# FFN tail and phase hand-over: early norms and transposes of tiles 0 and 1, early first weights for the next phase, reordered PLE prologue

A Trainium2 kernel in Tile, reviewed for correctness before it was run.

## The reference

~~~python
import jax, jax.numpy as jnp
from jax import lax
import numpy as np
D_MODEL = 1024
BATCH = 1
SEQ = 512
DEPTH = 2
HEAD_DIM = 64
HG_HEADS = 4
HG_WIDTH = HG_HEADS * HEAD_DIM
HG_CHUNK = 64
ATT_HEADS = 8
ATT_KV_HEADS = 2
ATT_WIDTH = ATT_HEADS * HEAD_DIM
ATT_KV_WIDTH = ATT_KV_HEADS * HEAD_DIM
WINDOW = 128
ROPE_THETA = 10000.0
SG_GROUPS = 4
SG_WIDTH = SG_GROUPS * HEAD_DIM
SG_CHUNK = 128
MIX_WIDTH = HG_WIDTH + ATT_WIDTH + SG_WIDTH
IN_SPLITS = (HG_WIDTH, HG_WIDTH, HG_WIDTH, HG_WIDTH,
             ATT_WIDTH, ATT_KV_WIDTH, ATT_KV_WIDTH,
             SG_WIDTH, SG_WIDTH)
IN_WIDTH = sum(IN_SPLITS)
D_FF = 2816
PLE_DIM = 256
N_NORMS = 8
EPS = 1e-6
MASK_VALUE = -1e30
LB_FLOOR = 1e-30
kernel_name = "hybrid_hgrn2_swa_sink_sgu_macaron"
def rmsnorm(x, g):
    xf = x.astype(jnp.float32)
    y = xf * lax.rsqrt(jnp.mean(xf * xf, axis=-1, keepdims=True) + EPS)
    return (y * g.astype(jnp.float32)).astype(x.dtype)
def layernorm(x, g):
    xf = x.astype(jnp.float32)
    mu = jnp.mean(xf, axis=-1, keepdims=True)
    xc = xf - mu
    y = xc * lax.rsqrt(jnp.mean(xc * xc, axis=-1, keepdims=True) + EPS)
    return (y * g.astype(jnp.float32)).astype(x.dtype)
def swiglu(x, w_gu, w_down):
    gate, up = jnp.split(x @ w_gu, 2, axis=-1)
    return (jax.nn.silu(gate) * up) @ w_down
def rope(x, pos):
    half = x.shape[-1] // 2
    inv = ROPE_THETA ** (-jnp.arange(half, dtype=jnp.float32) / half)
    ang = pos.astype(jnp.float32)[..., None] * inv
    cos = jnp.cos(ang)[:, :, None, :]
    sin = jnp.sin(ang)[:, :, None, :]
    xf = x.astype(jnp.float32)
    x1, x2 = xf[..., :half], xf[..., half:]
    return jnp.concatenate([x1 * cos - x2 * sin, x2 * cos + x1 * sin], axis=-1).astype(x.dtype)
def hgrn2(q, f_raw, i, lb):
    B, S, _ = q.shape
    C = HG_CHUNK
    n = S // C
    q = q.astype(jnp.float32)
    v = i.astype(jnp.float32)
    lb = lb.astype(jnp.float32)
    logf = jnp.logaddexp(jnp.log(jnp.maximum(lb, LB_FLOOR)),
                         jnp.log1p(-lb) + jax.nn.log_sigmoid(f_raw.astype(jnp.float32)))
    k = -jnp.expm1(logf)
    def heads(t):
        return t.reshape(B, n, C, HG_HEADS, HEAD_DIM).transpose(1, 0, 3, 2, 4)
    causal = jnp.tril(jnp.ones((C, C), dtype=bool))[:, :, None]
    def step(state, inp):
        qc, kc, vc, lc = inp
        b = jnp.cumsum(lc, axis=2)
        o_inter = jnp.einsum('bhcd,bhde->bhce', qc * jnp.exp(b), state)
        diff = b[:, :, :, None, :] - b[:, :, None, :, :]
        dec = jnp.where(causal, jnp.exp(jnp.where(causal, diff, 0.0)), 0.0)
        att = jnp.einsum('bhid,bhjd,bhijd->bhij', qc, kc, dec)
        o_intra = jnp.einsum('bhij,bhje->bhie', att, vc)
        b_last = b[:, :, -1:, :]
        new_state = (jnp.exp(b_last[:, :, 0, :])[..., None] * state
                     + jnp.einsum('bhcd,bhce->bhde', kc * jnp.exp(b_last - b), vc))
        return new_state, o_inter + o_intra
    s0 = jnp.zeros((B, HG_HEADS, HEAD_DIM, HEAD_DIM), jnp.float32)
    _, o = lax.scan(step, s0, (heads(q), heads(k), heads(v), heads(logf)))
    return o.transpose(1, 0, 3, 2, 4).reshape(B, S, HG_HEADS, HEAD_DIM)
def swa_sink_attention(q, k, v, sinks, pos):
    B, S, _ = q.shape
    G = ATT_HEADS // ATT_KV_HEADS
    nb = S // WINDOW
    q = rope(q.reshape(B, S, ATT_HEADS, HEAD_DIM), pos)
    k = rope(k.reshape(B, S, ATT_KV_HEADS, HEAD_DIM), pos)
    v = v.reshape(B, S, ATT_KV_HEADS, HEAD_DIM)
    qb = q.reshape(B, nb, WINDOW, ATT_KV_HEADS, G, HEAD_DIM)
    def with_prev(t):
        t = t.reshape(B, nb, WINDOW, ATT_KV_HEADS, HEAD_DIM)
        prev = jnp.concatenate([jnp.zeros_like(t[:, :1]), t[:, :-1]], axis=1)
        return jnp.concatenate([prev, t], axis=2)
    kk, vv = with_prev(k), with_prev(v)
    s = jnp.einsum('bnqkgd,bnskd->bnkgqs', qb, kk).astype(jnp.float32) * (HEAD_DIM ** -0.5)
    qi = jnp.arange(WINDOW)[:, None]
    sj = jnp.arange(2 * WINDOW)[None, :]
    rel = qi + WINDOW - sj
    band = (rel >= 0) & (rel < WINDOW)
    exists = (jnp.arange(nb)[:, None, None] * WINDOW + sj[None] - WINDOW) >= 0
    mask = (band[None] & exists)[None, :, None, None]
    s = jnp.where(mask, s, MASK_VALUE)
    sink = sinks.astype(jnp.float32).reshape(1, 1, ATT_KV_HEADS, G, 1, 1)
    m = jnp.maximum(jnp.max(s, axis=-1, keepdims=True), sink)
    pr = jnp.where(mask, jnp.exp(s - m), 0.0)
    denom = jnp.sum(pr, axis=-1, keepdims=True) + jnp.exp(sink - m)
    o = jnp.einsum('bnkgqs,bnskd->bnqkgd', (pr / denom).astype(v.dtype), vv)
    return o.reshape(B, S, ATT_WIDTH)
def spatial_gating(u, v, ln_g, w_s, b_s):
    B, S, _ = u.shape
    nc = S // SG_CHUNK
    u = jax.nn.gelu(u)
    v = layernorm(jax.nn.gelu(v), ln_g)
    vg = v.reshape(B, nc, SG_CHUNK, SG_GROUPS, HEAD_DIM)
    w = w_s * jnp.tril(jnp.ones((SG_CHUNK, SG_CHUNK), w_s.dtype))
    mix = jnp.einsum('gts,bnsgd->bntgd', w, vg) + b_s.T[:, :, None]
    return (u.reshape(B, nc, SG_CHUNK, SG_GROUPS, HEAD_DIM) * mix).reshape(B, S, SG_WIDTH)
def hybrid_layer(h, p_i, pos, lb, norm_g, w_in, w_out, ffn1_gu, ffn1_down, ffn2_gu, ffn2_down,
                 hg_norm_g, sinks, sg_ln_g, sg_w, sg_b, ple_proj, ple_gate):
    B, S, _ = h.shape
    h = h + 0.5 * rmsnorm(swiglu(rmsnorm(h, norm_g[0]), ffn1_gu, ffn1_down), norm_g[1])
    z = rmsnorm(h, norm_g[2]) @ w_in
    idx = [int(c) for c in np.cumsum(IN_SPLITS)[:-1]]
    hq, hf, hi, hg, aq, ak, av, su, sv = jnp.split(z, idx, axis=-1)
    o_a = hgrn2(hq, hf, hi, lb)
    o_a = rmsnorm(o_a, hg_norm_g) * jax.nn.sigmoid(hg.astype(jnp.float32).reshape(B, S, HG_HEADS, HEAD_DIM))
    o_a = o_a.reshape(B, S, HG_WIDTH).astype(h.dtype)
    o_b = swa_sink_attention(aq, ak, av, sinks, pos).astype(h.dtype)
    o_c = spatial_gating(su, sv, sg_ln_g, sg_w, sg_b).astype(h.dtype)
    mixed = jnp.concatenate([o_a, o_b, o_c], axis=-1) @ w_out
    h = h + rmsnorm(mixed, norm_g[3])
    h = h + 0.5 * rmsnorm(swiglu(rmsnorm(h, norm_g[4]), ffn2_gu, ffn2_down), norm_g[5])
    gate = jax.nn.sigmoid(rmsnorm(h, norm_g[6]) @ ple_gate)
    h = h + rmsnorm((p_i @ ple_proj) * gate, norm_g[7])
    return h
def setup_inputs(seed: int = 0) -> dict:
    key = jax.random.key(seed)
    ks = jax.random.split(key, 20)
    def nrm(k, shape, scale):
        return jax.random.normal(k, shape, jnp.float32) * scale
    x = nrm(ks[0], (BATCH, SEQ, D_MODEL), 1.0)
    p = nrm(ks[1], (DEPTH, BATCH, SEQ, PLE_DIM), 1.0)
    positions = (jnp.arange(SEQ, dtype=jnp.int32)[None, :]
                 + jax.random.randint(ks[2], (BATCH, 1), 0, 1024, dtype=jnp.int32))
    return {
        "x": x,
        "p": p,
        "positions": positions,
        "norm_gains": 1.0 + nrm(ks[3], (DEPTH, N_NORMS, D_MODEL), 0.05),
        "w_in": nrm(ks[4], (DEPTH, D_MODEL, IN_WIDTH), D_MODEL ** -0.5),
        "w_out": nrm(ks[5], (DEPTH, MIX_WIDTH, D_MODEL), MIX_WIDTH ** -0.5),
        "ffn1_gate_up": nrm(ks[6], (DEPTH, D_MODEL, 2 * D_FF), D_MODEL ** -0.5),
        "ffn1_down": nrm(ks[7], (DEPTH, D_FF, D_MODEL), D_FF ** -0.5),
        "ffn2_gate_up": nrm(ks[8], (DEPTH, D_MODEL, 2 * D_FF), D_MODEL ** -0.5),
        "ffn2_down": nrm(ks[9], (DEPTH, D_FF, D_MODEL), D_FF ** -0.5),
        "hgrn_lb_logits": nrm(ks[10], (DEPTH, HG_WIDTH), 0.5),
        "hgrn_norm_gain": 1.0 + nrm(ks[11], (DEPTH, HEAD_DIM), 0.05),
        "attn_sinks": nrm(ks[12], (DEPTH, ATT_HEADS), 0.5),
        "sg_ln_gain": 1.0 + nrm(ks[13], (DEPTH, SG_WIDTH), 0.05),
        "sg_spatial_w": nrm(ks[14], (DEPTH, SG_GROUPS, SG_CHUNK, SG_CHUNK), SG_CHUNK ** -0.5),
        "sg_spatial_b": 1.0 + nrm(ks[15], (DEPTH, SG_GROUPS, SG_CHUNK), 0.1),
        "ple_proj": nrm(ks[16], (DEPTH, PLE_DIM, D_MODEL), PLE_DIM ** -0.5),
        "ple_gate": nrm(ks[17], (DEPTH, D_MODEL, D_MODEL), D_MODEL ** -0.5),
    }
def reference(x, p, positions, norm_gains, w_in, w_out, ffn1_gate_up, ffn1_down, ffn2_gate_up,
              ffn2_down, hgrn_lb_logits, hgrn_norm_gain, attn_sinks, sg_ln_gain, sg_spatial_w,
              sg_spatial_b, ple_proj, ple_gate):
    probs = jax.nn.softmax(hgrn_lb_logits.astype(jnp.float32), axis=0)
    lower_bounds = jnp.cumsum(probs, axis=0) - probs[0]
    h = x
    for l in range(DEPTH):
        h = hybrid_layer(h, p[l], positions, lower_bounds[l], norm_gains[l], w_in[l], w_out[l],
                         ffn1_gate_up[l], ffn1_down[l], ffn2_gate_up[l], ffn2_down[l],
                         hgrn_norm_gain[l], attn_sinks[l], sg_ln_gain[l], sg_spatial_w[l],
                         sg_spatial_b[l], ple_proj[l], ple_gate[l])
    return h
_drawn_inputs = setup_inputs
def setup_inputs(seed=0):
    import zlib
    import numpy as np
    out = dict(_drawn_inputs(seed))
    spreads = {}
    factors = {'attn_sinks': 7.766, 'sg_ln_gain': 3.297, 'hgrn_norm_gain': 3.585}
    for name, (base, spread) in spreads.items():
        noise = np.random.default_rng([zlib.crc32(name.encode()), seed]).standard_normal(out[name].shape)
        drawn = base * np.exp(spread * noise) if base else spread * noise
        out[name] = __import__('jax').numpy.asarray(drawn.astype(out[name].dtype))
    for name, factor in factors.items():
        out[name] = (out[name] * factor).astype(out[name].dtype)
    return out
~~~

## The kernel before

This version passed the check below.

Parts that the change does not touch are left out, as marked.

~~~python
import math
from contextlib import ExitStack, contextmanager
from functools import partial
import numpy as np
import concourse.bass as bass
import concourse.tile as tile
from concourse import mybir
from concourse._compat import with_exitstack
F32 = mybir.dt.float32
F32R = mybir.dt.float32r
I32 = mybir.dt.int32
U8 = mybir.dt.uint8
BF16 = mybir.dt.bfloat16
AF = mybir.ActivationFunctionType
ALU = mybir.AluOpType
AX = mybir.AxisListType
PSUM = bass.MemoryType.PSUM
P = 128
D = 1024
S = 512
NT = S // P
KD = D // P
DFF = 2816
KF = DFF // P
EPS = 1e-6
NLEV = 7
TINY = 1e-30
CUT = 2.0 ** -60
ALL = slice(None)
# ... lines 30 to 63 left out
def kernel_body(ctx: ExitStack, tc: tile.TileContext, a: dict, out: bass.AP, phases=None):
    nc = tc.nc
    seq = phases or [(l, f) for l in range(2) for f in ("ffn1", "mix", "ffn2", "ple")]
    const = ctx.enter_context(tc.tile_pool(name="const", bufs=1))
    dpool = ctx.enter_context(tc.tile_pool(name="dpool", bufs=1, space=bass.MemoryType.DRAM))
    hT_pool = ctx.enter_context(tc.tile_pool(name="hT", bufs=5))
    wpool = ctx.enter_context(tc.tile_pool(name="w", bufs=5))
    small = ctx.enter_context(tc.tile_pool(name="small", bufs=8))
    psum = ctx.enter_context(tc.tile_pool(name="psum", bufs=2, space=PSUM))
    bpool = ctx.enter_context(tc.tile_pool(name="boundary", bufs=1))
    upool = ctx.enter_context(tc.tile_pool(name="tiles", bufs=1))
    U_BUFS = {"r": 5, "h": 8}
    PHASE = {"ffn": {"u": (4, 1024), "s": (4, 1024), "x": (4, 1024), "z": (5, 1024)},
# ... lines 77 to 79 left out
    def open_phase(kind):
        cur.update(kind=kind, pool=tc.alloc_tile_pool(name=f"{kind}{len(cur)}", reuse_waits="tile"))
    def close_phase():
        cur["pool"].release()
    def ctile(name, shape, dt=F32, bufs=1):
        return const.tile(shape, dt, tag=name, name=name, bufs=bufs)
    PS_BUFS = {"pg": 2, "pm": 4, "pt": 2}
    def ps(name, tag):
        return psum.tile([P, 512], F32, tag=tag, name=name, bufs=PS_BUFS[tag])
    def ut(name, tag, dt=F32):
        if tag in U_BUFS:
            return upool.tile([P, 512], dt, tag=tag, name=name, bufs=U_BUFS[tag])
        n, w = PHASE[cur["kind"]][tag]
        return cur["pool"].tile([P, w], dt, tag=tag, name=name, bufs=n)
    def bt(name):
        return ut(name, "r")
    def sm(name, w=1, tag="n"):
        return small.tile([P, 8], F32, tag="sm" + tag, name=name)[:, :w]
    def load_const(name, src, shape=None, dt=F32):
        t = ctile(name, shape or list(src.shape), dt)
        nc.sync.dma_start(t[:], src)
        return t
    HN = [slice(0, 512), slice(512, 1024)]
    def tsl(t):
        return slice(t * P, (t + 1) * P)
    ident = load_const("ident", a["c_ident"])
    h = [[ut("h", "h") for _ in range(2)] for _ in range(NT)]
    mhalf = ctile("mhalf", [P, 8])
    nc.vector.memset(mhalf[:], -0.5)
    WST = 2
    newest = {}
    def split_lo(out_, in_, hi, eng=nc.vector):
        newest["lo"] = eng.tensor_tensor(out=out_, in0=in_, in1=hi.bitcast(F32), op=ALU.subtract)
    def cast_hi(out_, in_):
        newest["hi"] = nc.scalar.copy(out_, in_)
    @contextmanager
    def behind(marks):
        with ExitStack() as st:
            for x in marks or ():
                st.enter_context(tc.issue_after(x.ins))
            yield
    def marks():
        return newest["hi"], newest["lo"]
    def w_pair():
        return tuple(wpool.tile([P, 1024], F32R, tag=x, name=x) for x in ("whi", "wlo"))
    def load_w(view, k=None, utag=None, eng=nc.vector):
        st = wpool.tile([P, 1024], F32, tag="wst", name="wst", bufs=WST)
        nc.sync.dma_start(st[:].rearrange("p (a b) -> p a b", a=k) if k else st[:], view)
        if isinstance(utag, list):
            hi, lo = utag
        elif utag and PHASE[cur["kind"]][utag][1] == 1024:
            hi, lo = ut("uwh", utag, F32R), ut("uwl", utag, F32R)
        elif utag:
            his = [ut("uwh", utag, F32R) for _ in range(2)]
            los = [ut("uwl", utag, F32R) for _ in range(2)]
            for n in range(2):
                cast_hi(his[n][:], st[:, n * 512:(n + 1) * 512])
                split_lo(los[n][:], st[:, n * 512:(n + 1) * 512], his[n][:], eng)
            return lambda c, w=512: (his[c // 512][:, c % 512:c % 512 + w], los[c // 512][:, c % 512:c % 512 + w])
        else:
            hi, lo = w_pair()
        cast_hi(hi[:], st[:])
        split_lo(lo[:], st[:], hi[:], eng)
        return lambda c, w=512: (hi[:, c:c + w], lo[:, c:c + w])
    def pow_mhalf(v, w=1, tag="n"):
        r = sm("r", w, tag)
        nc.gpsimd.tensor_tensor(out=r, in0=v, in1=mhalf[:, :w], op=ALU.pow)
        return r
    def load_gain(l, i):
        g = []
        for n in range(2):
            g.append(bpool.tile([P, 512], F32, tag="gain", name=f"gain{l}{i}{n}", bufs=4))
            tc.keep_in_program_order(nc.sync.dma_start(g[n][:], a["norm_gains"][l, i:i + 1, HN[n]].to_broadcast([P, 512])))
        return g
    def post_tile(t, parts, g, scale):
        sums = sm("ssq", 2)
        tmp = [bt("tmp") for _ in range(2)]
        v = sm("v")
        for n in range(2):
            nc.scalar.activation(tmp[n][:], parts[n], AF.Square, scale=1.0 / 32, accum_out=sums[:, n:n + 1])
            if n:
                nc.vector.tensor_scalar(out=v, in0=sums[:, 0:1], scalar1=sums[:, 1:2], scalar2=EPS, op0=ALU.add, op1=ALU.add)
            nc.vector.scalar_tensor_tensor(out=tmp[n][:], in0=parts[n], scalar=scale, in1=g[n][:],
                                           op0=ALU.mult, op1=ALU.mult)
        r = pow_mhalf(v)
        for n in range(2):
            nc.vector.scalar_tensor_tensor(out=h[t][n][:], in0=tmp[n][:], scalar=r, in1=h[t][n][:],
                                     op0=ALU.mult, op1=ALU.add)
    def big(name):
        return hT_pool.tile([P, 4, S], F32R, tag="hT", name=name)
    def new_hT(name, by_tile):
        return by_tile, [big(f"{name}{i}") for i in range(4)]
    def hT_cut(hT, q, t):
        by_tile, x = hT
        if by_tile:
            return x[t][:, q, :].rearrange("p (j s) -> p j s", j=4), x[t][:, 2 + q, :].rearrange("p (j s) -> p j s", j=4)
        return x[q][:, :, tsl(t)], x[2 + q][:, :, tsl(t)]
    def pre_tile(t, g, hT, tag="pt", later=False):
        ss = sm("ss", 2)
        hn = [bt("hn") for _ in range(2)]
        for n in range(2):
            nc.scalar.activation(hn[n][:], h[t][n][:], AF.Square, scale=1.0 / 32, accum_out=ss[:, n:n + 1])
        v = sm("v")
        nc.vector.tensor_scalar(out=v, in0=ss[:, 0:1], scalar1=ss[:, 1:2], scalar2=EPS, op0=ALU.add, op1=ALU.add)
        r = pow_mhalf(v)
        for n in range(2):
            nc.vector.scalar_tensor_tensor(out=hn[n][:], in0=h[t][n][:], scalar=r, in1=g[n][:], op0=ALU.mult, op1=ALU.mult)
        def turn(tag=tag, pin=lambda x: x):
            for q in range(2):
                pt = ps("ptr", tag)
                for j in range(4):
                    pin(nc.tensor.transpose(pt[:, j * P:(j + 1) * P], hn[q][:, j * P:(j + 1) * P], ident[:]))
                p3 = pt[:].rearrange("p (j s) -> p j s", j=4)
                hi, lo = hT_cut(hT, q, t)
                nc.scalar.copy(hi, p3)
                nc.vector.tensor_tensor(out=lo, in0=p3, in1=hi.bitcast(F32), op=ALU.subtract)
        if later:
            return turn
        turn()
    def split_ps(pt, name, tag):
        hi, lo = tag if isinstance(tag, list) else (ut(name + "h", tag, F32R), ut(name + "l", tag, F32R))
        nc.scalar.copy(hi[:], pt)
        nc.vector.tensor_tensor(out=lo[:], in0=pt, in1=hi[:].bitcast(F32), op=ALU.subtract)
        return hi, lo
    def mm3(acc, lhs, rhs, first, last, pin=lambda x: x):
        (lh, ll), (rh, rl) = lhs, rhs
        pin(nc.tensor.matmul(acc, lh, rh, start=first, stop=False))
        pin(nc.tensor.matmul(acc, lh, rl, start=False, stop=False))
        pin(nc.tensor.matmul(acc, ll, rh, start=False, stop=last))
    def mm1(acc, lhs, rhs, x, first, last):
        nc.tensor.matmul(acc, lhs[x == 2], rhs[x == 1], start=first, stop=last)
    def cut(pair, sl):
        return pair[0][:, sl], pair[1][:, sl]
    def hT_k(hT, k, tok):
        by_tile, x = hT
        if by_tile:
            t, c = tok.start // P, slice(k % 4 * P, (k % 4 + 1) * P)
            return x[t][:, k // 4, c], x[t][:, 2 + k // 4, c]
        return x[k // 4][:, k % 4, tok], x[2 + k // 4][:, k % 4, tok]
    TAIL = 4
    chains, turns = [], {}
    def turn(t, **kw):
        if t in turns:
            turns.pop(t)(**kw)
    FT = [0, 2]
    HALVES = [slice(0, 256), slice(256, 512)]
    def ffn(l, w_gu, w_down, i, ends, hook):
        def w_view(mp, gu, q):
            c0 = gu * DFF + mp * 256
            return w_gu[q * 512:(q + 1) * 512, c0:c0 + 256].rearrange("(k p) c -> p k c", p=P)
        def four(x):
            return x[:].rearrange("p (a b) -> p a b", a=4)
        open_phase("ffn")
        S = {x: [ut(f"S{x}{y}", "s" if x < 3 else "x", F32R) for y in "hl"] for x in (1, 2, 3, 4)}
        raw1 = [ut("wraw", "z") for _ in range(4)]
        first = [(ut("uwh", "u", F32R), ut("uwl", "u", F32R)) for _ in range(2)]
        w = {}
        for gu in range(2):
            for q in range(2):
                st = wpool.tile([P, 1024], F32, tag="wst", name="wst", bufs=WST)
                tc.keep_in_program_order(nc.sync.dma_start(four(st), w_view(0, gu, q)))
                hi, lo = first[q] if gu == 0 else w_pair()
                cast_hi(hi[:], st[:])
                split_lo(lo[:], st[:], hi[:], nc.gpsimd if gu == q == 0 and i == 0 else nc.vector)
                w[gu, q] = hi, lo
                if q and not gu:
                    yield marks()
        yield
        hT = hTs[i]
        turn(0)
        turn(1)
        def whole(half, q, staged=True):
            x = wpool.tile([P, 1024], F32, tag="wst", name="A32", bufs=WST) if staged else ut("A32", "z")
# ... lines 253 to 261 left out
        def load_raw(mp):
            raws[mp] = raw1 if mp == 1 else [ut("wraw", "z" if mp % 2 else "u") for _ in range(4)] if mp < NMP else []
            for j, x in enumerate(raws[mp]):
                pin(nc.sync.dma_start(four(x), w_view(mp, j % 2, j // 2)))
        def split(x):
# ... lines 267 to 272 left out
        def operands(mp):
            b11, b12, b21, b22 = raws[mp]
            load_raw(mp + 1)
            yield split(b11)
            yield split(b21)
            sub(b11, b12, b11)
            yield split(b11)
            sub(b11, b22, b11)
            sub(b21, b21, b11)
            yield split(b11)
            sub(b12, b22, b12)
            yield split(b22)
            yield split(b12)
            yield split(b21)
        def moving(kind):
            if kind in S:
                hi, lo = S[kind]
                return lambda k: (hi[:, k * 256:(k + 1) * 256], lo[:, k * 256:(k + 1) * 256])
            half, q = kind
            tok = HALVES[half]
            return lambda k: (hT[1][q][:, k, tok], hT[1][2 + q][:, k, tok])
        A11, A12, A22 = (0, 0), (0, 1), (1, 1)
        MS = [("M1", A11), ("M2", A12), ("M5", 1), ("M6", 2), ("M3", 4), ("M7", 3), ("M4", A22)]
        NMP = KF // 2
        gd = [dpool.tile([P, 1024], F32, tag=f"gd{m}", name=f"gd{m}", bufs=2) for m in range(NMP)]
        def pin(ins):
            return tc.keep_in_program_order(ins)
        def product(acc, w, kind, fresh):
# ... lines 301 to 333 left out
        LOOK = 4
# ... lines 335 to 339 left out
        def step(mp, name, kind, w):
# ... lines 341 to 346 left out
            X, Y, Z = (d.get(x) for x in "XYZ")
# ... lines 348 to 359 left out
            if name == "M3":
                d["G"] = ut("g", "z") if mp > NMP - 3 else wpool.tile([P, 1024], F32, tag="wst", name="g", bufs=WST)
# ... lines 362 to 374 left out
        with tc.manual_schedule(engines={mybir.EngineType.Activation, mybir.EngineType.DVE}):
            w1 = split(b11)
            w2 = split(b21)
            for gu in range(2):
                for m in range(2):
                    plain(acc, w, m, gu, HALVES[0])
                    if 2 * gu + m in FT:
                        turn(2 + FT.index(2 * gu + m), pin=pin)
            a21, a22 = whole(1, 0), whole(1, 1)
            make(1, a21, a22, ALU.add, a22)
# ... lines 385 to 389 left out
            plain_out(0)
            a11 = whole(0, 0, False)
            make(3, a11, a21, ALU.subtract, a21)
            make(2, a22, a11, ALU.subtract, a11)
# ... lines 394 to 416 left out
        mp1("M7", w7)
        held = (1, "M4", A22, w4)
        while True:
            prefetch(LOOK - len(queue))
            if not queue:
                break
            x = queue.pop(0)
            if x[:2] == (5, "M2"):
                hook(0)
            if x[1] == "M4" and x[0] < NMP - 1:
                held = x
                continue
            if x[1] == "M4":
                step(*held)
            step(*x)
            if x[1] == "M2" and x[0] < NMP - 1:
                step(*held)
        ORD = {0: "pt", 1: "pg", 2: "pm", 3: "pm"}
        accs = {}
        ws, gs = {}, {}
        def down(t, k):
            for n in range(2):
                if not k:
                    accs[t, n] = ps(f"acc{t}{n}", ORD[t])
                mm3(accs[t, n][:], cut(gs[k], tsl(t)), ws[k](n * 512), k == 0, False)
        for k in range(KF):
            if k == 4:
                gpost, npre = ends()
            if k == 6:
                hook(1)
            ws[k] = load_w(w_down[k * P:(k + 1) * P, :])
            if k % 2 == 0:
                gl, gh = ut("gl", "z", F32R), ut("gh", "z", F32R)
                nc.sync.dma_start(gl[:].bitcast(F32), gd[k // 2][:])
                nc.scalar.copy(gh[:], gl[:].bitcast(F32))
                nc.vector.tensor_tensor(out=gl[:], in0=gl[:].bitcast(F32), in1=gh[:].bitcast(F32), op=ALU.subtract)
            gs[k] = tuple(x[:, (k % 2) * 512:(k % 2 + 1) * 512] for x in (gh, gl))
            if k < KF - TAIL:
                for t in range(NT):
                    down(t, k)
        for t in range(NT):
            tail = [(n, k) for n in range(2) for k in range(KF - TAIL, KF)]
            for n, k in (sorted(tail, key=lambda x: x[1]) if t == NT - 1 else tail):
                mm3(accs[t, n][:], cut(gs[k], tsl(t)), ws[k](n * 512), False, k == KF - 1)
        for t in range(NT):
            chains.append((t, [accs[t, n][:] for n in range(2)], gpost, 0.5, npre))
        close_phase()
    def ple(l, i, ends):
        open_phase("ple")
        held = {x: [ut("uw", x, F32R) for _ in range(n)] for x, n in (("b", 2), ("c", 4), ("q", 4))}
        ys0 = [ut("y", "t") for _ in range(2)]
        wp = [load_w(a["ple_proj"][l, k * P:(k + 1) * P, :], utag="a") for k in range(2)]
        raw = [ut("praw", "r") for _ in range(2)]
        for j in range(2):
            nc.sync.dma_start(raw[j][:].rearrange("p (t c) -> p t c", t=2),
                              a["p"][l, 0, j * 256:(j + 1) * 256, :].rearrange("(t p) c -> p t c", p=P))
        pT = []
        for k in range(2):
            pt = ps("ppT", "pt")
            for t in range(NT):
                nc.tensor.transpose(pt[:, tsl(t)], raw[t // 2][:, (t % 2) * 256 + k * P:(t % 2) * 256 + (k + 1) * P], ident[:])
            pT.append(split_ps(pt[:], "pT", held["q"][2 * k:2 * k + 2]))
        wg = []
        for k in range(KD):
            wg.append(load_w(a["ple_gate"][l, k * P:(k + 1) * P, :], utag=(held["b"], held["c"][:2], held["c"][2:])[k] if k < 3 else None))
            if k in (1, 3):
                yield marks()
        hT = hTs[i]
        gpost, npre = ends()
        nturns = {}
        PT = [8, 2]
        for t in range(NT):
            pj = [ps("pj", "pm") for n in range(2)]
            gt = [ps("gate", "pg") for n in range(2)]
            if t == NT - 1 and nturns[0]:
                nturns[0]()
            for n in range(2):
                for k in range(2):
                    mm3(pj[n][:], cut(pT[k], tsl(t)), wp[k](n * 512), k == 0, k == 1)
            ks = list(range(KD)) if t < NT - 1 else [3, 4, 5, 6, 7, 0, 1, 2]
            steps = [(n, k) for n in range(2) for k in ks]
            if t == NT - 1:
                steps = [(n, k) for k in ks[:5] for n in range(2)] + [(n, k) for n in range(2) for k in ks[5:]]
            turn(t)
            for u, (n, k) in enumerate(steps):
                mm3(gt[n][:], hT_k(hT, k, tsl(t)), wg[k](n * 512), k == ks[0], k == ks[-1])
                if u == PT[0]:
                    turn(t + 1)
                if t == NT - 1 and u == PT[1] and nturns[1]:
                    nturns[1]()
            if t < NT - 1:
                ys = []
                for n in range(2):
                    y = ut("y", "t") if t else ys0[n]
                    nc.scalar.activation(y[:], gt[n][:], AF.Sigmoid)
                    nc.vector.tensor_tensor(out=y[:], in0=pj[n][:], in1=y[:], op=ALU.mult)
                    ys.append(y[:])
                post_tile(t, ys, gpost, 1.0)
                nturns[t] = npre(t, later=True)
                if t == NT - 2 and nturns[t]:
                    turns[t] = nturns[t]
        def last():
            for n in range(2):
                y = bt("y")
                nc.scalar.activation(y[:], gt[n][:], AF.Sigmoid)
                nc.vector.tensor_tensor(out=pj[n][:], in0=pj[n][:], in1=y[:], op=ALU.mult)
            return [x[:] for x in pj]
        chains.append((NT - 1, last, gpost, 1.0, npre))
        close_phase()
    mixers = any(f == "mix" for _, f in seq)
    C = {}
    def mix_setup():
# ... lines 529 to 546 left out
        pl = nc.scalar.preload_act_table_set("natural_log_exp_and_others")
        with tc.issue_after(tc.keep_in_program_order(pl).ins):
            nc.scalar.activation(e[:], e[:], AF.Exp)
            nc.vector.tensor_tensor(out=sm_[:], in0=e[:, 0:2], in1=e[:, 2:4], op=ALU.add)
# ... lines 551 to 556 left out
            nc.vector.tensor_tensor(out=LB[:, 2:4], in0=LB[:, 2:4], in1=pr[:, 0:2], op=ALU.subtract)
            nc.vector.tensor_scalar(out=T0, in0=LB, scalar1=TINY, scalar2=None, op0=ALU.max)
            nc.vector.tensor_tensor(out=KD_, in0=T0, in1=LB, op=ALU.subtract)
            nc.vector.tensor_scalar(out=T1, in0=T0, scalar1=1.0 / CUT, scalar2=1.0, op0=ALU.mult, op1=ALU.min)
            nc.vector.tensor_scalar(out=T0, in0=T0, scalar1=CUT, scalar2=None, op0=ALU.max)
            nc.scalar.activation(T0, T0, AF.Ln)
            nc.scalar.activation(T1, T1, AF.Ln)
            nc.vector.tensor_tensor(out=A_, in0=T0, in1=T1, op=ALU.add)
            nc.vector.tensor_scalar(out=OM, in0=LB, scalar1=-1.0, scalar2=1.0, op0=ALU.mult, op1=ALU.add)
            nc.vector.tensor_scalar(out=CC, in0=OM, scalar1=CUT, scalar2=None, op0=ALU.max)
            nc.scalar.activation(CC, CC, AF.Ln)
            nc.vector.tensor_tensor(out=CA, in0=CC, in1=A_, op=ALU.subtract)
# ... lines 569 to 572 left out
        nc.vector.tensor_copy(ang[:], pi[:])
        nc.vector.tensor_scalar(out=ang[:], in0=ang[:], scalar1=C["inv"][:, 0:1], scalar2=None, op0=ALU.mult)
        C1 = 6.28125
        r1 = 2 * math.pi - C1
# ... lines 577 to 580 left out
        MAGIC = 1.5 * 2 ** 23
        for nm, turn, off in (("sin", 0.0, 0.0), ("cos", 0.25, math.pi / 2)):
            tb = ctile(nm, [P, S])
            n_ = ut("nturn", "r")
            nc.vector.tensor_scalar(out=n_[:], in0=ang[:], scalar1=float(np.float32(1 / (2 * math.pi))), scalar2=turn, op0=ALU.mult, op1=ALU.add)
            nc.vector.tensor_scalar(out=n_[:], in0=n_[:], scalar1=MAGIC, scalar2=None, op0=ALU.add)
            nc.vector.tensor_scalar(out=n_[:], in0=n_[:], scalar1=MAGIC, scalar2=None, op0=ALU.subtract)
            src = ang
            for cst in (C1, C2, C3, C4):
                nc.vector.scalar_tensor_tensor(out=tb[:], in0=n_[:], scalar=-cst, in1=src[:], op0=ALU.mult, op1=ALU.add)
                src = tb
            if off:
                nc.vector.tensor_scalar(out=tb[:], in0=tb[:], scalar1=float(np.float32(off)), scalar2=None, op0=ALU.add)
            nc.vector.tensor_scalar(out=tb[:], in0=tb[:], scalar1=3.1415925, scalar2=-3.1415925, op0=ALU.min, op1=ALU.max)
            C[nm] = tb
# ... lines 596 to 601 left out
    def mix_params(l):
# ... lines 603 to 610 left out
        nc.sync.dma_start(d["sgb"][:], a["sg_spatial_b"][l].rearrange("g t -> t g"))
        raw = ut("sgw", "r")
        nc.sync.dma_start(raw[:].rearrange("p (g s) -> p g s", g=4), a["sg_spatial_w"][l].rearrange("g t s -> t g s"))
        triu = ut("triu", "r")
        nc.sync.dma_start(triu[:, :P], a["c_triu"])
        pt = ps("wT", "pt")
        for g in range(4):
            nc.tensor.transpose(pt[:, tsl(g)], raw[:, tsl(g)], ident[:])
        d["wT"] = ctile("wT", [P, 512])
        nc.vector.tensor_tensor(out=d["wT"][:].rearrange("p (g s) -> p g s", g=4), in0=pt[:].rearrange("p (g s) -> p g s", g=4),
                                in1=triu[:, :P].unsqueeze(1).to_broadcast([P, 4, P]), op=ALU.mult)
        return d
    def mix(l, i, ends, prms):
        yield from mix_body(l, i, ends, prms)
    def mix_body(l, i_, ends, prms):
        W = a["w_in"][l]
        tt, stt, ts_ = nc.vector.tensor_tensor, nc.vector.scalar_tensor_tensor, nc.vector.tensor_scalar
        act = nc.scalar.activation
        def rows_cols(c0, in_l=0):
            return [load_w(W[j * 256:(j + 1) * 256, c0:c0 + 512].rearrange("(k p) c -> p k c", p=P), 2,
                           "e" if j < in_l else None) for j in range(4)]
        def cols(c0):
            return [load_w(W[q * 512:(q + 1) * 512, c0:c0 + 256].rearrange("(k p) c -> p k c", p=P), 4) for q in range(2)]
        def tok_gemm(w, t, name):
            acc = ps(name, "pg")
            turn(t)
            for k in range(KD):
                if k == 3:
                    turn(t + 1)
                mm3(acc[:], hT_k(hT, k, tsl(t)), w[k // 2]((k % 2) * 512), k == 0, k == KD - 1)
            return acc
        def chan_gemm(w, m, name):
            acc = ps(name, "pg")
            for k in range(KD):
                mm3(acc[:], w[k // 4]((k % 4) * 256 + m * P, P), hT_k(hT, k, ALL), k == 0, k == KD - 1)
            return acc
        open_phase("mix")
        w = []
        for j in range(4):
            w.append(load_w(W[j * 256:(j + 1) * 256, 1792:].rearrange("(k p) c -> p k c", p=P), 2, "e" if j < 2 else None))
            if j in (1, 2):
                yield marks()
        hT = hTs[i_]
        prm = prms[i_]
        ug = []
        for t in range(NT):
            acc = tok_gemm(w, t, "sg")
            u = ut("ug", "l")
            act(u[:], acc[:], AF.Gelu_apprx_tanh)
            st6, mv = sm("bn6", 6, "s"), sm("mv", 3, "s")
            nc.vector.bn_stats(st6, u[:, 256:])
            nc.vector.bn_aggr(mv[:, 0:2], st6)
            ts_(out=mv[:, 2:3], in0=mv[:, 1:2], scalar1=EPS, scalar2=None, op0=ALU.add)
            r = pow_mhalf(mv[:, 2:3], tag="s")
            ts_(out=u[:, 256:], in0=u[:, 256:], scalar1=mv[:, 0:1], scalar2=r, op0=ALU.subtract, op1=ALU.mult)
            nc.gpsimd.tensor_tensor(out=u[:, 256:], in0=u[:, 256:], in1=prm["lng"][:], op=ALU.mult)
            ug.append(u)
        pl = tc.keep_in_program_order(nc.scalar.preload_act_table_set("natural_log_exp_and_others"))
        def lact(*args, **kw):
            with tc.issue_after(pl.ins):
                act(*args, **kw)
        lbp = {k_: v_[:, 2 * l:2 * l + 2] for k_, v_ in C["lb"].items()}
        w = cols(256)
        kk, lfT = [], []
        for c in range(2):
# ... lines 676 to 678 left out
            lact(L[:], z[:], AF.Abs)
            lact(L[:], L[:], AF.Exp, scale=-1.0)
            lact(L[:], L[:], AF.Ln, bias=1.0)
            stt(out=ls[:], in0=z[:], scalar=0.0, in1=L[:], op0=ALU.min, op1=ALU.subtract)
            stt(out=kx[:], in0=z[:], scalar=0.0, in1=L[:], op0=ALU.max, op1=ALU.add)
            lact(kx[:], kx[:], AF.Exp, scale=-1.0)
            ts_(out=kx[:], in0=kx[:], scalar1=sc["om"], scalar2=sc["kd"], op0=ALU.mult, op1=ALU.subtract)
            kk.append(kx)
            lact(L[:], ls[:], AF.Abs, bias=sc["cA"])
            lact(L[:], L[:], AF.Exp, scale=-1.0)
            lact(L[:], L[:], AF.Ln, bias=1.0)
            ts_(out=M[:], in0=ls[:], scalar1=sc["c"], scalar2=sc["A"], op0=ALU.add, op1=ALU.max)
            nc.vector.tensor_tensor(out=M[:], in0=M[:], in1=L[:], op=ALU.add)
            pt = ps("lfT", "pt")
            for n in range(NT):
                nc.tensor.transpose(pt[:, tsl(n)], M[:, tsl(n)], ident[:])
            lfT.append(split_ps(pt[:], "lfT", "e"))
        w = cols(0)
        qp = []
        dg, prods = [], []
        for c in range(2):
            z = chan_gemm(w, c, "zq")
            pads = [ut("qp", "e") for _ in range(2)]
            for i in range(2):
                for g in range(2):
                    act(pads[i][:, g * 256:(g + 1) * 256], z[:, i * 256:(i + 1) * 256], AF.Copy, scale=C["hm"][:, g:g + 1])
            qp.append(pads)
            prods.append(ut("qk", "t"))
            tt(out=prods[c][:], in0=z[:], in1=kk[c][:], op=ALU.mult)
        vt, gt = [ut("vt", "l") for _ in range(2)], [ut("gt", "p") for _ in range(2)]
        def gates(i):
            g, e = gt[i], ut("ge", "t")
            lact(e[:], g[:], AF.Abs)
            lact(e[:], e[:], AF.Exp, scale=-1.0)
            lact(e[:], e[:], AF.Ln, bias=1.0)
            stt(out=e[:], in0=g[:], scalar=0.0, in1=e[:], op0=ALU.min, op1=ALU.subtract)
# ... lines 715 to 720 left out
        def sgu(n):
            pm = ps("sgm", "pt")
            for g in range(4):
                pin(nc.tensor.matmul(pm[:, g * 64:(g + 1) * 64], prm["wT"][:, tsl(g)], ug[n][:, 256 + g * 64:256 + (g + 1) * 64], start=True, stop=True))
            for g in range(4):
                gs = slice(g * 64, (g + 1) * 64)
                stt(out=ug[n][:, gs], in0=pm[:, gs], scalar=prm["sgb"][:, g:g + 1], in1=ug[n][:, gs], op0=ALU.add, op1=ALU.mult)
        def sg_out(i):
            pt = ps("sgT", "pt")
# ... lines 730 to 735 left out
        KENG = [nc.vector, nc.gpsimd]
        def hgrn(n, c, sh):
            TG = "th"
            E = []
# ... lines 740 to 758 left out
            K, Q = [], []
# ... lines 760 to 846 left out
        kd, va, qr = [ut("kd", "p") for _ in range(2)], [], []
        def swap_halves(raw):
            sw = ut("sw", "r")
            for b in range(4):
                nc.sync.dma_start(sw[b * 32:b * 32 + 32, :], raw[(b ^ 1) * 32:(b ^ 1) * 32 + 32, :])
            return sw
        def rope(raw, sw, outs):
            t1 = ut("t1", "r")
            nc.gpsimd.tensor_tensor(out=t1[:], in0=raw[:], in1=C["cos"][:], op=ALU.mult)
            tt(out=raw[:], in0=sw[:], in1=C["sin"][:], op=ALU.mult)
            for rows, dst in outs:
                tt(out=dst[rows, :], in0=raw[rows, :], in1=t1[rows, :], op=ALU.add)
        def keys(raw, sw):
            rope(raw, sw, [(R0, kd[0]), (R1, kd[1])])
            nc.scalar.copy(kd[0][R1, :], kd[0][R0, :])
            nc.scalar.copy(kd[1][R0, :], kd[1][R1, :])
        def values_tok(raw, sw):
            pt = ps("avp", "pm")
            for n in range(NT):
                pin(nc.tensor.transpose(pt[:, tsl(n)], raw[:, tsl(n)], ident[:]))
            va.append(ut("va", "l"))
            nc.scalar.copy(va[0][:], pt[:])
        def query(raw, sw):
            q = ut("qr", "p")
            rope(raw, sw, [(ALL, q)])
            qr.append(q)
        fin = []
        LK = 7
        def products():
# ... lines 876 to 903 left out
            fin.append(late)
        def pin(ins):
            return tc.keep_in_program_order(ins)
        def attention(n):
# ... lines 908 to 937 left out
            PT = {}
# ... lines 939 to 960 left out
        X = [3, 3, 2, 8, 4, 2]
# ... lines 962 to 1019 left out
        U = [5, 1, 11, 13, 4, 2]
        nturns = {}
        for t in range(NT):
# ... lines 1023 to 1039 left out
            if t < NT - 1:
                post_tile(t, keep[0], gpost, 1.0)
                nturns[t] = npre(t, later=True)
                if t == NT - 2 and nturns[t]:
                    turns[t] = partial(nturns[t], "pm")
        chains.append((NT - 1, keep[0], gpost, 1.0, npre))
        close_phase()
    PRE = {"ffn1": 0, "mix": 2, "ffn2": 4, "ple": 6}
    hTs, aways = {}, {}
    def make_pre(i):
        if i >= len(seq):
            def fin(t, later=False):
                for n in range(2):
                    nc.sync.dma_start(out[0, tsl(t), HN[n]], h[t][n][:])
            return fin
        l, f = seq[i]
        g = load_gain(l, PRE[f])
        hTs[i] = new_hT(f"hT{i}", f == "ple")
        if f != "mix":
            return lambda t, tag="pt", later=False: pre_tile(t, g, hTs[i], tag, later)
        away = [[dpool.tile([P, 512], F32, tag=f"away{t}{n}", name=f"away{t}{n}") for n in range(2)] for t in range(NT)]
        aways[i] = away
        def pre(t, tag="pt", later=False):
            todo_ = pre_tile(t, g, hTs[i], tag, later)
            for n in range(2):
                nc.scalar.dma_start(away[t][n][:], h[t][n][:])
            return todo_
        return pre
    def maker(i):
        def ends():
            l, f = seq[i]
            return load_gain(l, PRE[f] + 1), make_pre(i + 1)
        return ends
    prms = {}
    state = {"setup": not mixers}
    def hook_for(i):
        def hook(part):
            if i + 1 < len(seq) and seq[i + 1][1] == "mix":
                if part and not state["setup"]:
                    mix_setup()
                    state["setup"] = True
                if not part:
                    prms[i + 1] = mix_params(seq[i + 1][0])
        return hook
    def phase(i):
        l, f = seq[i]
        if f == "mix":
            return mix(l, i, maker(i), prms)
        if f == "ple":
            return ple(l, i, maker(i))
        return ffn(l, a[f + "_gate_up"][l], a[f + "_down"][l], i, maker(i), hook_for(i))
    def drain(gen):
        for _ in gen:
            pass
    if seq[0][1] == "mix":
        hook_for(-1)(1)
        hook_for(-1)(0)
    def load_x(t):
        for n in range(2):
            nc.sync.dma_start(h[t][n][:], a["x"][0, tsl(t), HN[n]])
    load_x(0)
    pre = make_pre(0)
    load_x(1)
    pre(0)
    pre(1, "pm")
    run = phase(0)
    next(run)
    next(run)
    load_x(2)
    load_x(3)
    turns[2] = pre(2, later=True)
    turns[3] = pre(3, later=True)
    for i in range(len(seq)):
        drain(run)
        todo = list(chains)
        chains.clear()
        if i + 1 < len(seq):
            run = phase(i + 1)
            ahead = next(run)
        for t, parts, g, scale, npre in todo:
            with behind(ahead if t in (0, todo[0][0]) else None):
                post_tile(t, parts() if callable(parts) else parts, g, scale)
                turns[t] = npre(t, later=True)
            if turns[t] is None:
                del turns[t]
            if t == todo[0][0] and i + 1 < len(seq):
                ahead = next(run)
            if t < 2:
                with behind(ahead if t == 0 else None):
                    turn(t)
_INS = ["x", "p", "positions", "norm_gains", "w_in", "w_out", "ffn1_gate_up", "ffn1_down", "ffn2_gate_up", "ffn2_down",
        "hgrn_lb_logits", "hgrn_norm_gain", "attn_sinks", "sg_ln_gain", "sg_spatial_w", "sg_spatial_b", "ple_proj", "ple_gate"]
def kernel(**inputs):
    import concourse.bacc as _bacc
    from concourse.bass_utils import run_bass_kernel_spmd as _run
    nc = _bacc.Bacc("TRN2", target_bir_lowering=False, num_devices=1)
    arrays, aps = {}, {}
    named = {n: np.ascontiguousarray(inputs[n]) for n in _INS}
    named.update(shape_constants())
    for name, arr in named.items():
        arrays[f"in_{name}_dram"] = arr
        aps[name] = nc.dram_tensor(f"in_{name}_dram", arr.shape, mybir.dt.from_np(arr.dtype), kind="ExternalInput").ap()
    o = nc.dram_tensor("out_0_dram", (1, S, D), F32, kind="ExternalOutput").ap()
    with tile.TileContext(nc) as tc:
        kernel_body(tc, aps, o)
    r = _run(nc, [arrays], core_ids=[0])
    return r.results[0]["out_0_dram"]
~~~

## The change

The change shortens the gap between an FFN and the phase after it. While the last token tile's down-projection tail runs, tiles 0 and 1 already go through their post-norm, residual add and next pre-norm, and their transposes are pinned between the last matmuls on the tensor engine. The first weights of the next phase are loaded ahead of time into the spare `hT` slot and the spare weight pair. In PLE, the transposes of `p` and the embedding product of tile 0 move behind the gate matmuls, so the gate product can start as soon as tile 0 is transposed.

~~~diff
--- before.py
+++ after.py
@@ -177,14 +177,14 @@
     def pre_tile(t, g, hT, tag="pt", later=False):
         ss = sm("ss", 2)
         hn = [bt("hn") for _ in range(2)]
         for n in range(2):
-            nc.scalar.activation(hn[n][:], h[t][n][:], AF.Square, scale=1.0 / 32, accum_out=ss[:, n:n + 1])
+            newest["sq"] = nc.scalar.activation(hn[n][:], h[t][n][:], AF.Square, scale=1.0 / 32, accum_out=ss[:, n:n + 1])
         v = sm("v")
         nc.vector.tensor_scalar(out=v, in0=ss[:, 0:1], scalar1=ss[:, 1:2], scalar2=EPS, op0=ALU.add, op1=ALU.add)
         r = pow_mhalf(v)
         for n in range(2):
-            nc.vector.scalar_tensor_tensor(out=hn[n][:], in0=h[t][n][:], scalar=r, in1=g[n][:], op0=ALU.mult, op1=ALU.mult)
+            newest["hn"] = nc.vector.scalar_tensor_tensor(out=hn[n][:], in0=h[t][n][:], scalar=r, in1=g[n][:], op0=ALU.mult, op1=ALU.mult)
         def turn(tag=tag, pin=lambda x: x):
             for q in range(2):
                 pt = ps("ptr", tag)
                 for j in range(4):
@@ -215,9 +215,11 @@
         if by_tile:
             t, c = tok.start // P, slice(k % 4 * P, (k % 4 + 1) * P)
             return x[t][:, k // 4, c], x[t][:, 2 + k // 4, c]
         return x[k // 4][:, k % 4, tok], x[2 + k // 4][:, k % 4, tok]
-    TAIL = 4
+    def in_order(ins):
+        return tc.keep_in_program_order(ins)
+    TAIL, TURN = 4, {4: 0, 6: 1}
     chains, turns = [], {}
     def turn(t, **kw):
         if t in turns:
             turns.pop(t)(**kw)
@@ -453,58 +455,93 @@
             gs[k] = tuple(x[:, (k % 2) * 512:(k % 2 + 1) * 512] for x in (gh, gl))
             if k < KF - TAIL:
                 for t in range(NT):
                     down(t, k)
+        def parts(t):
+            return [accs[t, n][:] for n in range(2)]
         for t in range(NT):
             tail = [(n, k) for n in range(2) for k in range(KF - TAIL, KF)]
-            for n, k in (sorted(tail, key=lambda x: x[1]) if t == NT - 1 else tail):
-                mm3(accs[t, n][:], cut(gs[k], tsl(t)), ws[k](n * 512), False, k == KF - 1)
-        for t in range(NT):
-            chains.append((t, [accs[t, n][:] for n in range(2)], gpost, 0.5, npre))
+            if t == NT - 1:
+                early(i + 1)
+                for e in range(2):
+                    post_tile(e, parts(e), gpost, 0.5)
+                    turns[e] = npre(e, later=True)
+                tail.sort(key=lambda x: x[1])
+            for u, (n, k) in enumerate(tail):
+                mm3(accs[t, n][:], cut(gs[k], tsl(t)), ws[k](n * 512), False, k == KF - 1, pin)
+                if t == NT - 1 and u in TURN and (u == 4 or seq[i + 1][1] == "mix"):
+                    with behind(() if TURN[u] else (newest["sq"], newest["hn"])):
+                        turn(TURN[u], tag=("pg", "pt")[TURN[u]], pin=pin)
+        for t in (2, 3):
+            chains.append((t, parts(t), gpost, 0.5, npre))
         close_phase()
+    def mix_w(l, j):
+        return a["w_in"][l][j * 256:(j + 1) * 256, 1792:].rearrange("(k p) c -> p k c", p=P), 2
+    def ple_w(l, k):
+        return a["ple_gate"][l, k * P:(k + 1) * P, :], None
+    got = {}
+    def early(i):
+        l, f = seq[i]
+        view = mix_w if f == "mix" else ple_w
+        got[i] = []
+        if f == "mix":
+            x = big("w0")
+            got[i].append(load_w(*view(l, 0), [x[:, y:y + 2, :].rearrange("p a b -> p (a b)") for y in (0, 2)]))
+        got[i].append(load_w(*view(l, len(got[i]))))
     def ple(l, i, ends):
         open_phase("ple")
         held = {x: [ut("uw", x, F32R) for _ in range(n)] for x, n in (("b", 2), ("c", 4), ("q", 4))}
         ys0 = [ut("y", "t") for _ in range(2)]
-        wp = [load_w(a["ple_proj"][l, k * P:(k + 1) * P, :], utag="a") for k in range(2)]
         raw = [ut("praw", "r") for _ in range(2)]
         for j in range(2):
             nc.sync.dma_start(raw[j][:].rearrange("p (t c) -> p t c", t=2),
                               a["p"][l, 0, j * 256:(j + 1) * 256, :].rearrange("(t p) c -> p t c", p=P))
-        pT = []
-        for k in range(2):
-            pt = ps("ppT", "pt")
-            for t in range(NT):
-                nc.tensor.transpose(pt[:, tsl(t)], raw[t // 2][:, (t % 2) * 256 + k * P:(t % 2) * 256 + (k + 1) * P], ident[:])
-            pT.append(split_ps(pt[:], "pT", held["q"][2 * k:2 * k + 2]))
-        wg = []
-        for k in range(KD):
-            wg.append(load_w(a["ple_gate"][l, k * P:(k + 1) * P, :], utag=(held["b"], held["c"][:2], held["c"][2:])[k] if k < 3 else None))
-            if k in (1, 3):
+        wg = got[i]
+        for k in range(1, KD):
+            wg.append(load_w(*ple_w(l, k), (held["b"], held["c"][:2], held["c"][2:])[k - 1] if k < 4 else None))
+            if k == 4:
+                wp = [load_w(a["ple_proj"][l, x * P:(x + 1) * P, :], utag="a") for x in range(2)]
+            if k in (2, 4):
                 yield marks()
         hT = hTs[i]
         gpost, npre = ends()
         nturns = {}
         PT = [8, 2]
+        pT = []
+        def turn_p():
+            for k in range(2):
+                pt = ps("ppT", "pt")
+                for t in range(NT):
+                    nc.tensor.transpose(pt[:, tsl(t)], raw[t // 2][:, (t % 2) * 256 + k * P:(t % 2) * 256 + (k + 1) * P], ident[:])
+                pT.append(split_ps(pt[:], "pT", held["q"][2 * k:2 * k + 2]))
+        def embed(t, pj):
+            for n in range(2):
+                for k in range(2):
+                    mm3(pj[n][:], cut(pT[k], tsl(t)), wp[k](n * 512), k == 0, k == 1)
         for t in range(NT):
             pj = [ps("pj", "pm") for n in range(2)]
             gt = [ps("gate", "pg") for n in range(2)]
             if t == NT - 1 and nturns[0]:
                 nturns[0]()
-            for n in range(2):
-                for k in range(2):
-                    mm3(pj[n][:], cut(pT[k], tsl(t)), wp[k](n * 512), k == 0, k == 1)
+            if t:
+                embed(t, pj)
             ks = list(range(KD)) if t < NT - 1 else [3, 4, 5, 6, 7, 0, 1, 2]
             steps = [(n, k) for n in range(2) for k in ks]
+            if t == 0:
+                steps = [(n, k) for k in ks for n in range(2)]
             if t == NT - 1:
                 steps = [(n, k) for k in ks[:5] for n in range(2)] + [(n, k) for n in range(2) for k in ks[5:]]
             turn(t)
             for u, (n, k) in enumerate(steps):
                 mm3(gt[n][:], hT_k(hT, k, tsl(t)), wg[k](n * 512), k == ks[0], k == ks[-1])
                 if u == PT[0]:
                     turn(t + 1)
+                    if not t:
+                        turn_p()
                 if t == NT - 1 and u == PT[1] and nturns[1]:
                     nturns[1]()
+            if not t:
+                embed(t, pj)
             if t < NT - 1:
                 ys = []
                 for n in range(2):
                     y = ut("y", "t") if t else ys0[n]
@@ -644,13 +681,12 @@
             for k in range(KD):
                 mm3(acc[:], w[k // 4]((k % 4) * 256 + m * P, P), hT_k(hT, k, ALL), k == 0, k == KD - 1)
             return acc
         open_phase("mix")
-        w = []
-        for j in range(4):
-            w.append(load_w(W[j * 256:(j + 1) * 256, 1792:].rearrange("(k p) c -> p k c", p=P), 2, "e" if j < 2 else None))
-            if j in (1, 2):
-                yield marks()
+        w = got[i_]
+        for j in (2, 3):
+            w.append(load_w(*mix_w(l, j)))
+            yield marks()
         hT = hTs[i_]
         prm = prms[i_]
         ug = []
         for t in range(NT):
@@ -1116,18 +1152,15 @@
         if i + 1 < len(seq):
             run = phase(i + 1)
             ahead = next(run)
         for t, parts, g, scale, npre in todo:
-            with behind(ahead if t in (0, todo[0][0]) else None):
+            with behind(ahead if t == todo[0][0] else None):
                 post_tile(t, parts() if callable(parts) else parts, g, scale)
                 turns[t] = npre(t, later=True)
             if turns[t] is None:
                 del turns[t]
             if t == todo[0][0] and i + 1 < len(seq):
                 ahead = next(run)
-            if t < 2:
-                with behind(ahead if t == 0 else None):
-                    turn(t)
 _INS = ["x", "p", "positions", "norm_gains", "w_in", "w_out", "ffn1_gate_up", "ffn1_down", "ffn2_gate_up", "ffn2_down",
         "hgrn_lb_logits", "hgrn_norm_gain", "attn_sinks", "sg_ln_gain", "sg_spatial_w", "sg_spatial_b", "ple_proj", "ple_gate"]
 def kernel(**inputs):
     import concourse.bacc as _bacc
~~~

## The check

The check is the build for the chip, then a run in the instruction-level simulator with its race detector on. The run must end, and the outputs must be finite and agree with the reference within bounds. The ways it can end:

A. it passes
B. a data race: two accesses to the same memory (SBUF, PSUM or DRAM) that nothing orders, a PSUM bank conflict among them
C. a semaphore race: a wait that different increments can meet, or an increment or clear that is not ordered with a wait and can change what the wait sees
D. deadlock or hang: instructions wait on each other for ever, whether the build finds the cycle, the simulator stops, or the run times out
E. NaN or inf turns up in an output or on the way
F. wrong values: finite, but they differ from the reference by more than the check allows
G. a read of memory that was never written or still holds another tile's data, or an access out of bounds
H. the build refuses the kernel: no space, an operand or instruction that the hardware rules do not allow, or a check of the builder such as low-precision accumulation
I. the chip stops the program with an error

## The review, before the run

**`r` slots (5), FFN to PLE.** This is the tightest count. First-write order is tmp0×2, hn0×2, tmp1×2, hn1×2, praw×2, tmp2×2, hn2×2, tmp3×2, hn3×2.
- Inside the FFN, hn0 and tmp1 hold four slots. hn1a takes the fifth and hn1b takes one that tmp1 frees. None of this needs hn0 to be released.
- PLE now holds praw until `turn_p()` and hn1 until `turn(t + 1)` at `u == PT[0]`. hn1(2) + praw(2) + tmp2a fill all five slots, so tmp2b waits for code traced later.
- That release needs only the `turn(1)` transposes. Their input hn1 is done. Their `pt` banks were freed by `post_tile(0)`. They are not pinned in PLE. None of it needs `post_tile(2)`, so PE can take them as ready work.
- Afterwards hn2 + hn3 hold four and wait for `turn(2)` and `turn(3)`, as before.

**Pinned PE order in the tail.** The order is tails 0, 1, 2, then tail 3 at u=0..4, `turn(0)`, u=5..6, `turn(1)` (mix only), u=7.
- `turn(0)` needs hn0, from accs[0], and two `pg` banks, released when `post_tile(1)` has read accs[1].
- `turn(1)` uses `pt`, released by `post_tile(0)`.
- No operand comes from u≥5 of tile 3, so the pins close no cycle.
- `behind((newest["sq"], newest["hn"]))` puts `turn(0)`'s evacuation after tile 1's Square and scale. Neither needs `turn(0)`.

**`hT` slots (5).** The FFN's four tiles plus `big("w0")` make five. The next `hT` tiles are first written after w0 and take the FFN's four, whose last readers are the gate/up products before the down loop. w0 is released by the SG gemm. PLE allocates no w0.

**`whi`/`wlo` (5).** Tail weights 18..21 hold four pairs and `early` takes the pair freed by k=17. Mix j=2,3 wait for pairs 18 and 19, read last at u=1 and u=3, before `turn(0)`. PLE keeps pairs for k=0,4,5,6,7, which is five; k=1..3 go to `held` through `[k - 1]`.

**PSUM.** `pj` for tile 0 is first written in `embed` after the gates and takes the `pm` banks that `post_tile(2)` frees. `gt` follows `turn(0)` in `pg`. Each accumulator is a full 512-fp32 bank. The Trainium skill, "PSUM — Partial Sum Buffer", says a first matmul clears written-bits only in its own bank, so interleaving n=0 and n=1 in `steps` for t=0 is safe. Start and stop still follow `ks[0]` and `ks[-1]`.

**Shapes and indices.** `mix_w` returns `(view, 2)` and `ple_w` returns `(view, None)`, matching `load_w(view, k, utag)`. The w0 halves `x[:, y:y + 2, :]` flatten to a contiguous [128, 1024] F32R operand; the list branch writes each fully before any matmul reads it. Columns 1792: of 2304 are the 512 SG columns. `got[i]` lists stay in k or j order. Early loads never touch a phase pool, so `close_phase()` cannot pull them away.

**Turn bookkeeping.** turns[0] is popped in every FFN. turns[1] is popped there before mix, or at t=0, u=8 in PLE. turns[2] and turns[3] come from the main loop. Mix and PLE still yield twice, matching the two `next(run)` calls. Every FFN is followed by mix or PLE, so `seq[i + 1]` exists.

**Gains and spill.** `gpost` and `npre` come from k == 4, before use, in four gain slots. The `away` copies read `h` after the residual add; tile dependencies order them.

**Numerics.** Products, splits and accumulation order within each bank are unchanged.

Least trust: tmp2b waiting on `turn(1)` in PLE. It closes because those transposes have no dependency on the stalled chain.

A 0.79, B 0.02, C 0.01, D 0.09, E 0.01, F 0.03, G 0.02, H 0.03, I 0.00
Forecast: A

## The result

The version passed the check. It also gave the right result on a Trainium2 chip.

## Which parts matter

Each of these was run through the same check:

- the change without its part at lines 468 to 482 (from `wp = [load_w(a["ple_proj"][l, k * P:(k + 1) * P, :], utag="a") for k i`) of the kernel before: passed the check

## Why

The check passed, so the account below explains by reading why the riskiest places hold. Every slip named here is not run.

**The five `r` slots at the FFN-to-PLE hand-over.** In code order the holders are `hn` of tile 0, `hn` of tile 1, `praw`, then `tmp` of tile 2.
- The pinned `turn(TURN[u], tag=("pg", "pt")[TURN[u]], pin=pin)` at `u == 4` reads tile 0's `hn` and frees two slots; with the one already free, they serve the two `praw` and the first `tmp` of tile 2.
- Tile 1's `hn`, the two `praw` and the first `tmp` of tile 2 then fill the tag. The second `tmp` waits for a reader that the code writes later, `turn(t + 1)` at `u == PT[0]`.
- Those transposes read a finished `hn` and write two `pt` banks, which `accs[0, n]` gave up once `post_tile(0)` had read them. The gate matmuls written before them need tile 0's `hT`, the weights `wg[0]` to `wg[4]` and `pg` banks. None of these needs `post_tile(2)`, so the wait ends.

**Pinned order in the tail.** `turn(0)` takes the `pg` banks of `accs[1, n]`, whose last readers are in `post_tile(1)`. The `behind((newest["sq"], newest["hn"]))` edge puts its evacuation after tile 1's Square and scale. Tile 1's second `hn` takes a slot from tile 1's own `tmp`, not from tile 0's `hn`, so the edge closes no cycle.

**Early weights.** `TAIL` is 4, so weights 18 to 21 hold four of the five `whi`/`wlo` pairs and `early` takes the fifth. For the mix phase the other early weight goes to `big("w0")`, the fifth `hT` slot. Neither lies in a phase pool, so `close_phase()` does not release them. A phase-pool tag would have put the operand in a pool that closes before the next phase reads it.

**PLE lists.** `wg` starts with k=0, so the `held` tuple is indexed `[k - 1]` under `k < 4`. Writing `[k]` would have run past its three entries at k=3. `embed(t, pj)` for tile 0 comes after `turn_p()` has filled `pT`. Left before the gate loop, it would have indexed an empty list.

**Written-bits.** Tile 0's gate now alternates n=0 and n=1, but each accumulator is its own [128, 512] fp32 tile. The Trainium skill, "PSUM — Partial Sum Buffer", gives 512 fp32 values to a bank and limits the clear of a group's first matmul to its own bank. With two such groups inside one bank on the same partitions, the second group's first matmul would have cleared the first group's bits and, on the chip, given wrong sums without an error.

**What the extra run adds.** Lines 468 to 482 are the old PLE prologue: `wp`, `raw`, the early `pT` transposes and the `wg` loop over all eight weights. With that part of the change left out, the check still passed. Read that way, the early `ple_gate` load goes unused and the `p` transposes are made twice. `turn_p()` still reads `praw` late, so the tight `r` count was exercised there too. The prologue order is therefore not what makes the rest safe.

**What is not settled.** No run leaves out the pinned tail, the `w0` slot or the `behind` edge, so none is shown to be necessary. `early(i + 1)` needs a following phase in `seq`. The default sequence ends in `ple`, and a `phases` list ending in an FFN would index past the end (not run).

## On a chip

The result reports a right answer on a Trainium2 chip as well, so the simulator pass does not stand alone. How often the chip ran, and whether the hand-over became shorter there, rests on nothing shown.

## The review in hindsight

The forecast was right. The deciding step was the count "hn1(2) + praw(2) + tmp2a fill all five slots", followed to its release: the review showed that the `turn(1)` transposes depend on nothing that waits for `tmp2b`. That closed the deadlock suspicion, to which it still gave 0.09.

Two steps were thinner than they should be. The count takes for granted that tile 0's `hn` is already gone when the second `praw` and `tmp2a` arrive. That release is the pinned `turn(0)` in the tail, and the review does not name it there. Also, "Every FFN is followed by mix or PLE, so `seq[i + 1]` exists" holds for the default sequence only, because `tile_hybrid_trunk_kernel` accepts any `phases`. Neither affects this check, since `kernel` passes no `phases`.

The run that keeps the old prologue bears out that the reordered PLE prologue was not carrying the correctness of the rest.

## What to carry to other kernels

When work is moved ahead of a phase boundary, list the holders of each shared slot tag in first-write order, and follow every full tag to the instruction that frees a slot. Then check that this instruction needs nothing from the waiter, whether through a bank, a pinned order or an added edge. When two accumulation groups that both start are interleaved in the same partition quadrant, confirm that each has its own PSUM bank. Place weights loaded early in pools that outlive the phase, and recount their slots against what the old phase still holds.
